# A change to a kernel

A Trainium2 kernel in Tile for eight cores. Each change is traced through the code before it is run; then its result is given, and at the end why.

## The inputs

From the reference program:

~~~python
D_MODEL = 2048
BATCH = 1
SEQ = 256
DEPTH = 1
SG_GROUPS = 8
SG_GROUP_DIM = 128
SG_WIDTH = SG_GROUPS * SG_GROUP_DIM
SG_CHUNK = 128
N_HEADS = 8
N_KV_HEADS = 2
HEAD_DIM = 128
Q_PER_KV = N_HEADS // N_KV_HEADS
Q_WIDTH = N_HEADS * HEAD_DIM
KV_WIDTH = N_KV_HEADS * HEAD_DIM
WINDOW = 128
BLOCK = 128
ROPE_THETA = 500000.0
ROT_DIM = HEAD_DIM // 4
N_BRANCHES = 2
D_FF = 5632
CONV_WIDTH = 3
EPS = 1e-6
MASK_VALUE = -1e30
IN_WIDTH = 2 * SG_WIDTH + Q_WIDTH + 2 * KV_WIDTH + N_BRANCHES * D_MODEL
kernel_name = "hybrid_sgmlp_swa_sink_convffn_block"
_drawn_inputs = setup_float32
def setup_float32(seed: int = 0) -> dict:
    key = jax.random.key(0)
    ks = jax.random.split(key, 20)
    f32 = jnp.float32
    def nrm(k, shape, scale):
        return jax.random.normal(k, shape, f32) * scale
    def gain(k, n):
        return 1.0 + 0.05 * jax.random.normal(k, (DEPTH, n), f32)
    return {
        "x": nrm(ks[0], (BATCH, SEQ, D_MODEL), 1.0),
        "norm_mix_pre": gain(ks[1], D_MODEL),
        "w_in": nrm(ks[2], (DEPTH, D_MODEL, IN_WIDTH), D_MODEL ** -0.5),
        "sg_ln_g": gain(ks[3], SG_WIDTH),
        "sg_ln_b": nrm(ks[4], (DEPTH, SG_WIDTH), 0.02),
        "sg_w": nrm(ks[5], (DEPTH, SG_GROUPS, SG_CHUNK, SG_CHUNK), SG_CHUNK ** -0.5),
        "sg_b": 1.0 + nrm(ks[6], (DEPTH, SG_GROUPS, SG_CHUNK), 0.05),
        "attn_sink": nrm(ks[7], (DEPTH, N_HEADS), 1.0),
        "w_branch_a": nrm(ks[8], (DEPTH, SG_WIDTH, D_MODEL), SG_WIDTH ** -0.5),
        "w_branch_b": nrm(ks[9], (DEPTH, Q_WIDTH, D_MODEL), Q_WIDTH ** -0.5),
        "w_out": nrm(ks[10], (DEPTH, D_MODEL, D_MODEL), D_MODEL ** -0.5),
        "norm_mix_post": gain(ks[11], D_MODEL),
        "norm_ffn_pre": gain(ks[12], D_MODEL),
        "w_up": nrm(ks[13], (DEPTH, D_MODEL, 2 * D_FF), D_MODEL ** -0.5),
        "conv_w": nrm(ks[14], (DEPTH, CONV_WIDTH, 2 * D_FF), CONV_WIDTH ** -0.5),
        "conv_b": nrm(ks[15], (DEPTH, 2 * D_FF), 0.01),
        "w_down": nrm(ks[16], (DEPTH, D_FF, D_MODEL), D_FF ** -0.5),
        "norm_ffn_post": gain(ks[17], D_MODEL),
    }
def setup_float32(seed=0):
    import zlib
    import numpy as np
    out = dict(_drawn_inputs(seed))
    spreads = {}
    factors = {'sg_ln_b': 5.192, 'attn_sink': 42.656, 'conv_b': 6.996}
    for name, (base, spread) in spreads.items():
        noise = np.random.default_rng([zlib.crc32(name.encode()), seed]).standard_normal(out[name].shape)
        drawn = base * np.exp(spread * noise) if base else spread * noise
        out[name] = __import__('jax').numpy.asarray(drawn.astype(out[name].dtype))
    for name, factor in factors.items():
        out[name] = (out[name] * factor).astype(out[name].dtype)
    return out
def setup_inputs():
    return {k: jnp.asarray(v).astype(jnp.bfloat16) for k, v in setup_float32(0).items()}
~~~

## The kernel

This version passes the check below.

~~~python
import numpy as np
from concourse import mybir
import concourse.bass as bass
from concourse.replica_groups import get_cc_xor_peer_info
ALL = ("core_a", "core_b", "hbm")
BF = mybir.dt.bfloat16
F32 = mybir.dt.float32
AF = mybir.ActivationFunctionType
OP = mybir.AluOpType
AX = mybir.AxisListType
ET = mybir.EngineType
P = 128
D = 2048
KD = 16
FF = 5632
FC = 704
EPS = 1e-6
SC = float(128 ** -0.5)
def input_shard_spec():
    return {
        "sg_ln_g": (None, ALL),
        "sg_ln_b": (None, ALL),
        "sg_w": (None, ALL, None, None),
        "sg_b": (None, ALL, None),
        "attn_sink": (None, ALL),
        "w_branch_a": (None, None, ALL),
        "w_branch_b": (None, None, ALL),
        "w_out": (None, None, ALL),
        "norm_mix_post": (None, ALL),
        "w_down": (None, None, ALL),
        "norm_ffn_post": (None, ALL),
    }
def _tables():
    pos = np.arange(256, dtype=np.float32)
    inv = np.float32(500000.0) ** (-np.arange(0, 32, 2, dtype=np.float32) / np.float32(32))
    ang = pos[:, None] * inv[None, :].astype(np.float32)
    cos, sin = np.cos(ang), np.sin(ang)
    base = np.concatenate([cos[:128], sin[:128], cos[128:], sin[128:]], 1)
    rope = np.zeros((8, 128, 66), np.float32)
    for c in range(8):
        rope[c, :, 0:64] = base
        rope[c, :, 64] = c in (0, 2)
        rope[c, :, 65] = c not in (0, 2)
    return rope
def kernel(tc, ins, outs):
    nc = tc.nc
    rope_d = nc.inline_tensor(_tables(), name="const_rope")
    with (
        tc.sbuf_pool(name="sb", bufs=1) as sb,
        tc.psum_pool(name="ps", bufs=1) as psp,
        nc.allow_non_contiguous_dma(reason="column slices"),
        tc.manual_schedule(engines={ET.PE, ET.DVE, ET.Activation, ET.Pool, ET.SP}),
    ):
        _emit(tc, nc, sb, psp, ins, outs, rope_d)
def _emit(tc, nc, sb, psp, ins, outs, rope_d):
    V, A, G, T, S = nc.vector, nc.scalar, nc.gpsimd, nc.tensor, nc.sync
    ds = bass.ds
    def st(shape, dt, name, tag=None):
        return sb.tile(shape, dt, name=name, tag=tag or name)
    PA = [psp.tile([P, 512], F32, name=f"PA{i}") for i in range(4)]
    PB = [psp.tile([P, 512], F32, name=f"PB{i}") for i in range(4)]
    x_r = ins["x"][0].rearrange("(t p) d -> p t d", p=P)
    xt = st([P, 2, D], BF, "xt")
    va = st([32, P], BF, "va")
    lngr = st([1, 2, P], BF, "lngr")
    cb = st([P, 384], BF, "cb")
    ident, mask0, mask1 = cb[:, 0:128], cb[:, 128:256], cb[:, 256:384]
    G.memset(cb[:], 0.0)
    G.affine_select(out=ident, in_=ident, compare_op=OP.not_equal, fill=1.0, base=0, pattern=[[-1, P]], channel_multiplier=1)
    for q in range(4):
        S.dma_start(out=xt[:, :, q * 512:q * 512 + 512], in_=x_r[:, :, q * 512:q * 512 + 512])
    A.dma_start(out=va[0:16, :], in_=ins["norm_mix_pre"][0].rearrange("(r c) -> r c", c=P))
    A.dma_start(out=va[16:32, :], in_=ins["norm_ffn_pre"][0].rearrange("(r c) -> r c", c=P))
    ps_ = S.partition_id()
    pg = G.partition_id()
    pv = V.partition_id()
    warm = st([1, 2], F32, "warm")
    V.memset(warm[:], 0.0)
    A.activation(warm[:], warm[:], AF.Gelu_apprx_tanh)
    onesb = st([P, P], BF, "onesb")
    V.memset(onesb[:], 1.0)
    onesf = st([P, P], F32, "onesf")
    V.memset(onesf[:], 1.0)
    mhalf = st([P, 2], F32, "mhalf")
    V.memset(mhalf[:], -0.5)
    cD = st([P, 2], BF, "cD")
    V.memset(cD[:, 0:1], 1.0 / D)
    V.memset(cD[:, 1:2], 2.0 / D)
    recent = []
    def load(out, in_, depth=3, after=None):
        b = S.dma_start(out=out, in_=in_)
        if after is not None:
            tc.add_manual_dep(b.ins, after.ins.name, mybir.DependencyInfo(mybir.DependencyClass.Sync, mybir.DependencyReason.DATA), reason="load after")
        if len(recent) >= depth:
            tc.add_manual_dep(b.ins, recent[-depth].ins.name, mybir.DependencyInfo(mybir.DependencyClass.Sync, mybir.DependencyReason.DATA), reason="load depth")
        recent.append(b)
    wkv = st([P, KD, 64], BF, "wkv")
    w1 = st([P, KD, 256], BF, "w1")
    wq = st([P, KD, P], BF, "wq")
    lng = st([P, 2, P], BF, "lng")
    sgw = st([P, P], BF, "sgw")
    wg = [st([P, KD, 256], BF, f"wg{b}") for b in range(2)]
    wbr = [st([P, 8, 256], BF, f"wbr{b}") for b in range(2)]
    wo = st([P, KD, 256], BF, "wo")
    g3b = st([P, 256], BF, "g3b")
    win_r = ins["w_in"][0].rearrange("(k p) c -> p k c", p=P)
    wup_r = ins["w_up"][0].rearrange("(k p) c -> p k c", p=P)
    quarters = [slice(j * 4, j * 4 + 4) for j in range(4)]
    for ks in (slice(0, 8), slice(8, 16)):
        load(wkv[:, ks, :], win_r[:, ks, ds(ps_ * 64 + 3072, 64)], 5)
    for ks in quarters:
        load(w1[:, ks, :], win_r[:, ks, ds((ps_ // 2) * 256 - (ps_ % 2) * 1024 + 1024, 256)], 5)
    for ks in quarters:
        load(wq[:, ks, :], win_r[:, ks, ds(ps_ * 128 + 2048, 128)])
    def load_wg(b, qs=quarters):
        for ks in qs:
            load(wg[b][:, ks, :], win_r[:, ks, ds(ps_ * 256 + (3584 + 2048 * b), 256)])
    load_wg(0, quarters[:2])
    S.dma_start(out=sgw[:], in_=ins["sg_w"][0, 0])
    vg = st([4, P], BF, "vg")
    S.dma_start(out=vg[0:2, :], in_=ins["norm_mix_post"][0].rearrange("(r c) -> r c", c=P))
    S.dma_start(out=vg[2:4, :], in_=ins["norm_ffn_pre"][0, ds(ps_ * 256, 256)].rearrange("(r c) -> r c", c=P))
    load_wg(0, quarters[2:])
    load_wg(1)
    sgb = st([1, P], BF, "sgb")
    sinkb = st([P, 1], BF, "sinkb")
    for b, n in ((1, "w_branch_b"), (0, "w_branch_a")):
        for ks in quarters[:2]:
            load(wbr[b][:, ks, :], ins[n][0].rearrange("(k p) c -> p k c", p=P)[:, ks, :])
    for ks in quarters:
        load(wo[:, ks, :], ins["w_out"][0].rearrange("(k p) c -> p k c", p=P)[:, ks, :], 3)
    wupA = st([P, KD, 2, 256], BF, "wupA")
    def load_wupA(q, after=(None, None)):
        ks = quarters[q]
        for g_ in range(2):
            load(wupA[:, ks, g_, :], wup_r[:, ks, ds(ps_ * FC + g_ * FF, 256)], 3, after[g_])
    load_wupA(0)
    wupB0 = st([P, 4, 2, 448], BF, "wupB0", "xt")
    wupB1 = st([P, 12, 2, 448], BF, "wupB1")
    def wB(k, g_, c):
        return wupB0[:, k, g_, c] if k < 4 else wupB1[:, k - 4, g_, c]
    def load_wupB():
        for k0 in range(0, 16, 2):
            for g_ in range(2):
                o = wupB0[:, k0:k0 + 2, g_, :] if k0 < 4 else wupB1[:, k0 - 4:k0 - 2, g_, :]
                load(o, wup_r[:, k0:k0 + 2, ds(ps_ * FC + (256 + g_ * FF), 448)], 3 if k0 < 4 else 4)
    rtab = st([P, 2, 2, 64], F32, "rtab")
    rt = st([P, 66], F32, "rt")
    G.dma_start(out=rt[:], in_=rope_d[ds(pg, 1), :, :].rearrange("o p c -> (o p) c"))
    A.dma_start(out=lngr[:, 0, :], in_=ins["sg_ln_g"][0:1, :])
    A.dma_start(out=lngr[:, 1, :], in_=ins["sg_ln_b"][0:1, :])
    A.dma_start(out=sgb[:], in_=ins["sg_b"][0])
    A.dma_start(out=sinkb[:], in_=ins["attn_sink"][0:1, 0:1].partition_broadcast(P))
    flat = "p r t c -> p r (t c)"
    rk = st([P, 8, 2, 64], BF, "rk")
    rs = st([P, 8, 2, 2], F32, "rs")
    aTa = st([P, 8, 256], BF, "aTa")
    bTx = st([P, 9, 256], BF, "bTx")
    bTa = bTx[:, 0:8, :]
    ma = [st([P, 8, 2, P], BF, f"ma{h}") for h in range(2)]
    sfb = [st([P, 8, 3], F32, f"sfb{h}") for h in range(2)]
    yaf = [st([P, 8, 128], F32, f"ya{h}") for h in range(2)]
    sa = [st([P, 8, 1], F32, f"sa{h}") for h in range(2)]
    sbb = [st([P, 8, 2], F32, f"sbb{h}") for h in range(2)]
    acta1 = st([P, 8, 2, 256], BF, "acta1")
    acta2 = st([P, 8, 2, 256], BF, "acta2")
    yav = [t[:].bitcast(BF)[:, :, 0:256] for t in yaf]
    uv = st([P, 2, 2, P], BF, "uv")
    shared = [t[:] for t in [uv, rk, rs, aTa, bTx, *ma, *yaf, *sa, *sbb, *sfb, acta1, acta2]]
    with tc.collective(replica_groups=[list(range(8))], shared_outs=shared, sems=28) as cc:
        sems = iter(cc.sems)
        def ag(dst, src, pat="R p f -> S p R f"):
            sem = next(sems)
            inc = cc.remote_dma_broadcast_einops(dst, src, remote_sem=sem, repeat=pat)
            cc.wait_inc(sem, inc, acquire=[dst])
        def swap_uv():
            sem, sent = next(sems), next(sems)
            incs = set()
            for arm in tc.SwitchCoreId([ET.Pool]):
                par = arm.logical % 2
                peer = get_cc_xor_peer_info(arm.logical, 1, node_id_4=arm.node_id_4)
                cc.remote_dma(uv[:, par], ge[:, 1 - par], remote_sem=sem, local_sem=sent, pid=peer.peer_pid, routing_id=peer.peer_routing_id, dma_engine_mask=peer.peer_dma_mask)
                n = bin(peer.peer_dma_mask).count("1")
                incs.add(n)
            (n,) = incs
            cc.wait_inc(sem, n, acquire=[uv[:]])
            return lambda: cc.wait_inc(sent, n, acquire_for_writing=[ge[:]], block_collective=True)
        def rsq(out, in_):
            G.tensor_tensor(out, in_, mhalf[0:in_.shape[0], 0:in_.shape[1]], OP.pow)
        def rowbc(dst_ps, r_col, name):
            dg = st([P, P], F32, name, "dg" + name[-1])
            V.tensor_scalar(dg[:], identf[:], r_col, None, OP.mult)
            return lambda: T.matmul(dst_ps, onesf[:], dg[:], start=True, stop=True)
        rtv = rt[:, 0:64].rearrange("p (t s c) -> p t s c", t=2, s=2)
        for t in range(2):
            G.tensor_copy(rtab[:, t, 0, 0:32].rearrange("p (a c) -> p a c", a=2), rtv[:, t, 0:1, :].to_broadcast([P, 2, 16]))
        G.tensor_scalar(rtab[:, :, 0, 32:48], rtv[:, :, 1, :], -1.0, None, OP.mult)
        G.tensor_copy(rtab[:, :, 0, 48:64], rtv[:, :, 1, :])
        G.tensor_scalar(rtab[:, :, 1, :], rtab[:, :, 0, :], rt[:, 64:65], None, OP.mult)
        G.tensor_scalar(rtab[:, :, 1, 0:32], rtab[:, :, 1, 0:32], rt[:, 65:66], None, OP.add)
        G.affine_select(out=mask0, in_=mask0, compare_op=OP.is_ge, fill=-1e30, base=0, pattern=[[-1, P]], channel_multiplier=1)
        G.affine_select(out=mask1, in_=mask1, compare_op=OP.is_ge, fill=-1e30, base=0, pattern=[[1, P]], channel_multiplier=-1)
        sx4 = st([P, 2, 2], F32, "sx4")
        jk = [st([P, 2, 2, 256], F32, "jka"), st([P, 2, 2, 256], F32, "jkb")]
        for c in range(2):
            for t in range(2):
                A.activation(jk[t][:].rearrange("p a b c -> p (a b c)").bitcast(BF)[:, c * 1024:(c + 1) * 1024], xt[:, t, c * 1024:(c + 1) * 1024], AF.Square, accum_out=sx4[:, t, c:c + 1])
        for _ in range(18):
            T.matmul(PB[2][:, 0:128], onesb[:], onesb[:], start=True, stop=True)
        gps = PB[3][:, 0:16].bitcast(BF)
        T.transpose(gps, va[:], ident[0:32, 0:32])
        gc = st([P, 32], F32, "gc")
        V.tensor_copy(gc[:], gps)
        g0c, g2c = gc[:, 0:16], gc[:, 16:32]
        identf = st([P, P], F32, "identf")
        V.tensor_copy(identf[:], ident)
        hT = st([P, KD, 256], BF, "hT")
        xg2 = st([P, KD, 256], BF, "xg2")
        sx = st([P, 2], F32, "sx")
        mx = st([P, 2], F32, "mx")
        rx = st([P, 2], F32, "rx")
        xps = []
        for q in range(4):
            xp = PA[q][:].bitcast(BF).rearrange("p (k c) -> p k c", k=4)
            xps.append(xp)
            for k in range(4):
                for t in range(2):
                    kk = q * 4 + k
                    T.transpose(xp[:, k, t * 128:(t + 1) * 128], xt[:, t, kk * 128:(kk + 1) * 128], ident)
            for k in range(4):
                V.tensor_scalar(hT[:, q * 4 + k, :], xp[:, k, :], g0c[:, q * 4 + k:q * 4 + k + 1], None, OP.mult)
            if q < 2:
                for k in range(4):
                    A.mul(xg2[:, q * 4 + k, :], xp[:, k, :], g2c[:, q * 4 + k:q * 4 + k + 1])
        G.tensor_tensor(sx[:], sx4[:, :, 0], sx4[:, :, 1], OP.add)
        G.tensor_scalar(mx[:], sx[:], 1.0 / D, EPS, OP.mult, OP.add)
        rsq(rx[:], mx[:])
        rxb = rx[:].unsqueeze(2)
        kvp = PB[0][:, 0:128].rearrange("p (t c) -> p t c", t=2)
        zp = [PB[1][:, 0:256], PB[2][:, 0:256]]
        def zpass(ks):
            for k in ks:
                for t in range(2):
                    T.matmul(zp[t], hT[:, k, t * 128:(t + 1) * 128], w1[:, k, :], start=(k == 0), stop=(k == KD - 1))
        for t in range(2):
            for k in range(KD):
                T.matmul(kvp[:, t, :], hT[:, k, t * 128:(t + 1) * 128], wkv[:, k, :], start=(k == 0), stop=(k == KD - 1))
                if t == 0 and k in (13, 15):
                    zpass([(k - 13) // 2])
        xo = st([P, 2, 256], BF, "xo")
        V.tensor_copy(xo[:], xt[:, :, ds(pv * 256, 256)])
        t1 = st([P, 2, 2, 32], F32, "t1")
        t2 = st([P, 2, 2, 32], F32, "t2")
        kvs = st([P, 2, 64], BF, "kvs")
        qb = st([P, 2, P], BF, "qb")
        V.tensor_tensor(rtab[:], rtab[:], rx[:].unsqueeze(2).unsqueeze(3).to_broadcast([P, 2, 2, 64]), OP.mult)
        V.tensor_tensor(t1[:, :, 1, :], kvp[:, :, 0:32], rtab[:, :, 1, 0:32], OP.mult)
        V.tensor_tensor(t2[:, :, 1, 0:16], kvp[:, :, 16:32], rtab[:, :, 1, 32:48], OP.mult)
        V.tensor_tensor(t2[:, :, 1, 16:32], kvp[:, :, 0:16], rtab[:, :, 1, 48:64], OP.mult)
        V.tensor_tensor(kvs[:, :, 32:64], kvp[:, :, 32:64], rxb.to_broadcast([P, 2, 32]), OP.mult)
        V.tensor_tensor(kvs[:, :, 0:32], t1[:, :, 1, :], t2[:, :, 1, :], OP.add)
        ag(rk[:], kvs[:], "R p t f -> S p R t f")
        for q in range(2, 4):
            for k in range(4):
                V.tensor_scalar(xg2[:, q * 4 + k, :], xps[q][:, k, :], g2c[:, q * 4 + k:q * 4 + k + 1], None, OP.mult)
        rb = [rowbc(PB[3][:, 256 + t * 128:384 + t * 128], rx[:, t:t + 1], f"dgx{t}") for t in range(2)]
        sinkf = st([P, 2], F32, "sinkf")
        V.tensor_copy(sinkf[:, 0:1], sinkb[:])
        V.tensor_scalar(sinkf[:, 1:2], sinkb[:], -1.0, None, OP.mult)
        zpass(range(2, KD))
        rbc = st([P, 256], F32, "rbc")
        ge = st([P, 2, 2, P], BF, "ge")
        lst = st([P, 2, 2], F32, "lst")
        junk = st([P, 256], BF, "junk")
        for t in range(2):
            A.activation(ge[:, :, t, :], zp[t].rearrange("p (r c) -> p r c", r=2), AF.Gelu_apprx_tanh, scale=rx[:, t:t + 1], accum_out=lst[:, t, 0:1])
        for t in range(2):
            A.activation(junk[:].rearrange("p (r c) -> p r c", r=2), ge[:, :, t, :], AF.Square, accum_out=lst[:, t, 1:2])
        A.activation(warm[:], mhalf[0:1, :], AF.Exp)
        V.tensor_copy(uv[:, ds(pv % 2, 1)].rearrange("p o t c -> p (o t) c"), ge[:, ds(pv % 2, 1)].rearrange("p o t c -> p (o t) c"))
        swapped = swap_uv()
        ag(rs[:], lst[:], "R p t f -> S p R t f")
        qp = [PA[t][:, 0:128] for t in range(2)]
        for t in range(2):
            for k in range(KD):
                T.matmul(qp[t], hT[:, k, t * 128:(t + 1) * 128], wq[:, k, :], start=(k == 0), stop=(k == KD - 1))
        def qrope(t):
            V.tensor_tensor(t1[:, t, 0, :], qp[t][:, 0:32], rtab[:, t, 0, 0:32], OP.mult)
            V.tensor_tensor(t2[:, t, 0, 0:16], qp[t][:, 16:32], rtab[:, t, 0, 32:48], OP.mult)
            V.tensor_tensor(t2[:, t, 0, 16:32], qp[t][:, 0:16], rtab[:, t, 0, 48:64], OP.mult)
            V.tensor_scalar(qb[:, t, 32:128], qp[t][:, 32:128], rx[:, t:t + 1], None, OP.mult)
        kq = st([P, 2, 2, 64], BF, "kq")
        vv = st([P, 2, 2, 64], BF, "vv")
        hb = (pv // 4) * 2
        qrope(0)
        V.tensor_copy(kq[:].rearrange("p t r c -> p r t c"), rk[:, ds(hb, 2), :, :])
        V.tensor_copy(vv[:].rearrange("p t r c -> p r t c"), rk[:, ds(hb + 4, 2), :, :])
        qrope(1)
        V.tensor_tensor(qb[:, :, 0:32], t1[:, :, 0, :], t2[:, :, 0, :], OP.add)
        kT = st([P, 256], BF, "kT")
        gb0 = [PA[2], PA[3]]
        gb1 = [[PB[1], PB[2]], [PA[0], PB[0]]]
        gmm = [(dt, k) for k in range(KD) for dt in range(2)]
        def gates(n):
            for _ in range(n):
                dt, k = gmm.pop(0)
                T.matmul(gb0[dt][:, 0:256], wg[0][:, k, dt * 128:(dt + 1) * 128], hT[:, k, :], start=(k == 0), stop=(k == KD - 1))
        def gates1(h):
            for k in range(KD):
                for dt in range(2):
                    T.matmul(gb1[h][dt][:, 0:128], wg[1][:, k, dt * 128:(dt + 1) * 128], hT[:, k, h * 128:(h + 1) * 128], start=(k == 0), stop=(k == KD - 1))
        kTp = PB[0][:, 128:256].bitcast(BF)
        for t in range(2):
            T.transpose(kTp[:, t * 128:(t + 1) * 128], kq[:, t].rearrange("p r c -> p (r c)"), ident)
        V.tensor_copy(kT[:], kTp)
        gates(4)
        for f in rb:
            f()
        V.tensor_copy(rbc[:], PB[3][:, 256:512])
        qTp = PB[3][:, 0:128].bitcast(BF)
        for t in range(2):
            T.transpose(qTp[:, t * 128:(t + 1) * 128], qb[:, t, :], ident)
        gates(4)
        qT = st([P, 256], BF, "qT")
        V.tensor_copy(qT[:], qTp)
        sp = PB[1][:].rearrange("p (h c) -> p h c", h=2)
        for h in range(2):
            T.matmul(sp[:, h, :], qT[:, h * 128:(h + 1) * 128], kT[:], start=True, stop=False)
            T.matmul(sp[:, h, (1 - h) * 128:(2 - h) * 128], ident, mask0 if h == 0 else mask1, start=False, stop=True)
        wTp = PB[2][:, 0:64].bitcast(BF)
        T.transpose(wTp, sgw[:], ident)
        lnp = PB[0][:, 256:512]
        T.matmul(lnp, onesb[0:1, :], lngr[:].rearrange("o a c -> o (a c)"), start=True, stop=True)
        gates(16)
        rm = st([P, 2], F32, "rm")
        V.tensor_reduce(rm[:], sp, AX.X, OP.max)
        nm = st([P, 2], F32, "nm")
        V.tensor_scalar(nm[:], rm[:], -SC, sinkf[:, 1:2], OP.mult, OP.min)
        es = st([P, 2], F32, "es")
        V.tensor_scalar(es[:], nm[:], sinkf[:, 0:1], None, OP.add)
        wT = st([P, P], BF, "wT")
        A.copy(wT[:], wTp)
        A.copy(lng[:].rearrange("p a c -> p (a c)"), lnp)
        pr = st([P, 2, 256], BF, "pr")
        dn = st([P, 2], F32, "dn")
        for h in range(2):
            A.activation(pr[:, h, :], sp[:, h, :], AF.Exp, bias=nm[:, h:h + 1], scale=SC, accum_out=dn[:, h:h + 1])
        ee = st([P, 2], F32, "ee")
        A.activation(ee[:], es[:], AF.Exp)
        ln = st([P, 2, 2], F32, "ln")
        V.tensor_reduce(ln[:], rs[:].rearrange("p (a b) t s -> p b t s a", b=2)[:, 0], AX.X, OP.add)
        V.tensor_scalar(ln[:], ln[:], 1.0 / 1024, None, OP.mult)
        mu2 = st([P, 2], F32, "mu2")
        V.tensor_tensor(mu2[:], ln[:, :, 0], ln[:, :, 0], OP.mult)
        var = st([P, 2], F32, "var")
        V.scalar_tensor_tensor(var[:], ln[:, :, 1], EPS, mu2[:], OP.add, OP.subtract)
        rl = st([P, 2], F32, "rl")
        rsq(rl[:], var[:])
        uTp = PB[2][:, 64:192].bitcast(BF)
        for t in range(2):
            T.transpose(uTp[:, t * 128:(t + 1) * 128], uv[:, 1, t, :], ident)
        uT = st([P, 256], BF, "uT")
        A.copy(uT[:], uTp)
        V.tensor_tensor(dn[:], dn[:], ee[:], OP.add)
        V.reciprocal(dn[:], dn[:])
        for h in range(2):
            V.tensor_scalar(pr[:, h, :], pr[:, h, :], dn[:, h:h + 1], None, OP.mult)
        vn = st([P, 2, P], BF, "vn")
        for t in range(2):
            V.tensor_scalar(vn[:, t, :], uv[:, 0, t, :], ln[:, t, 0:1], rl[:, t:t + 1], OP.subtract, OP.mult)
        V.tensor_tensor(vn[:], vn[:], lng[:, 0:1, :].to_broadcast([P, 2, P]), OP.mult)
        V.tensor_tensor(vn[:], vn[:], lng[:, 1:2, :].to_broadcast([P, 2, P]), OP.add)
        pTp = PB[3][:, 0:256].bitcast(BF).rearrange("p (h k c) -> p h k c", h=2, k=2)
        for h in range(2):
            for kt in range(2):
                T.transpose(pTp[:, h, kt, :], pr[:, h, kt * 128:(kt + 1) * 128], ident)
        pTs = st([P, 2, 2, P], BF, "pTs")
        A.copy(pTs[:], pTp)
        gates(4)
        vz = PB[0][:, 0:256].rearrange("p (t c) -> p t c", t=2)
        for t in range(2):
            T.matmul(vz[:, t, :], vn[:, t, :], wT[:], start=True, stop=False)
            T.matmul(vz[:, t, :], onesb[0:1, :], sgb[:], start=False, stop=True)
        bp = PA[1][:, 0:256].rearrange("p (h c) -> p h c", h=2)
        for h in range(2):
            for kt in range(2):
                T.matmul(bp[:, h, :], vv[:, kt].rearrange("p r c -> p (r c)"), pTs[:, h, kt, :], start=(kt == 0), stop=(kt == 1))
        gates(len(gmm))
        aT = st([P, 256], BF, "aT")
        V.tensor_tensor(aT[:], vz.rearrange("p t c -> p (t c)"), uT[:], OP.mult)
        swapped()
        ag(aTa[:], aT[:])
        bT = st([P, 256], BF, "bT")
        A.copy(bT[:], bp.rearrange("p h c -> p (h c)"))
        ag(bTa, bT[:])
        vb = st([4, P], BF, "vb")
        vx = st([5, 2, 4, P], BF, "vx")
        for gv_, off in ((0, 0), (1, FF)):
            G.dma_start(out=vx[:, gv_, 0:3, :], in_=ins["conv_w"][0, :, ds(pg * FC + off, 640)].rearrange("j (r c) -> r j c", c=P))
            G.dma_start(out=vx[:, gv_, 3, :], in_=ins["conv_b"][0, ds(pg * FC + off, 640)].rearrange("(r c) -> r c", c=P))
            G.dma_start(out=vb[0:3, gv_ * 64:gv_ * 64 + 64], in_=ins["conv_w"][0, :, ds(pg * FC + (off + 640), 64)])
            G.dma_start(out=vb[3:4, gv_ * 64:gv_ * 64 + 64], in_=ins["conv_b"][0:1, ds(pg * FC + (off + 640), 64)])
        th = [st([P, 2, 256], BF, f"th{b}") for b in range(2)]
        zgt = st([P, 2, 2, 256], F32, "zgt", "jkb")
        for dt in range(2):
            V.tensor_tensor(zgt[:, 0, dt], gb0[dt][:, 0:256], rbc[:], OP.mult)
        A.activation(th[0][:], zgt[:, 0], AF.Tanh, scale=0.5)
        def tanh1(h):
            hs = slice(h * 128, (h + 1) * 128)
            for dt in range(2):
                V.tensor_tensor(zgt[:, 1, dt, hs], gb1[h][dt][:, 0:128], rbc[:, hs], OP.mult)
            A.activation(th[1][:, :, hs], zgt[:, 1, :, hs], AF.Tanh, scale=0.5)
        gates1(0)
        xoT = PA[0][:, 0:256].bitcast(BF).rearrange("p (d c) -> p d c", d=2)
        vgp = PA[0][:, 256:258].bitcast(BF)
        T.transpose(vgp, vg[:], ident[0:4, 0:4])
        for dt in range(2):
            for t in range(2):
                T.transpose(xoT[:, dt, t * 128:(t + 1) * 128], xo[:, t, dt * 128:(dt + 1) * 128], ident)
        tanh1(0)
        vc = st([P, 56], F32, "vc")
        V.memset(vc[:], 0.0)
        V.tensor_copy(vc[:, 0:4], vgp)
        g1o, g2o = vc[:, 0:2], vc[:, 2:4]
        g12 = st([P, 2], F32, "g12")
        V.tensor_tensor(g12[:], g1o, g2o, OP.mult)
        xg1 = st([P, 2, 256], BF, "xg1")
        V.tensor_tensor(xg1[:], xoT, g1o.unsqueeze(2).to_broadcast([P, 2, 256]), OP.mult)
        wdt = [st([P, 3, 5, 256], BF, "wd0", "wg0"), st([P, 3, 5, 256], BF, "wd1", "wg1"), st([P, 9, 256], BF, "wd2", "w1"), st([P, 1, 5, 256], BF, "wd3", "wq")]
        wdh = wdt[2][:, 5:9]
        wds = [wdt[0][:, 0], wdt[0][:, 1], wdt[0][:, 2], wdt[1][:, 0], wdt[1][:, 1], wdt[1][:, 2], wdt[2][:, 0:5], wdt[3][:, 0]]
        gbt = st([P, 2, 2, 2, P], F32, "gbt", "jka")
        brb = [[[PA[1], PB[3]], [PB[1], PB[2]]], [[PA[1], PB[3]], [PA[2], PA[3]]]]
        m = [st([P, 2, P], BF, f"m{h}") for h in range(2)]
        def branch(b, src, h, dt):
            hs = slice(h * 128, (h + 1) * 128)
            p_ = brb[h][b][dt][:, hs]
            for r in range(8):
                T.matmul(p_, wbr[b][:, r, dt * 128:(dt + 1) * 128], src[:, r, hs], start=(r == 0), stop=(r == 7))
            V.scalar_tensor_tensor(gbt[:, h, b, dt, :], th[b][:, dt, hs], 1.0, p_, OP.add, OP.mult)
        for h in range(2):
            if h == 1:
                gates1(1)
                tanh1(1)
            for dt in range(2):
                branch(0, aTa, h, dt)
            for dt in range(2):
                branch(1, bTa, h, dt)
                mlast = V.tensor_tensor(m[h][:, dt, :], gbt[:, h, 0, dt, :], gbt[:, h, 1, dt, :], OP.add)
                ag(ma[h][:, :, dt, :], m[h][:, dt, :])
        yb = [[PA[2][:, 0:128], PA[3][:, 0:128]], [PB[1][:, 0:128], PB[2][:, 0:128]]]
        spq = [PB[0][:, 0:4], PB[3][:, 0:4]]
        ss = [st([P, 4], F32, f"ss{h}") for h in range(2)]
        q1 = [st([P, 2, P], BF, f"q1{h}", f"m{h}") for h in range(2)]
        q2 = [st([P, 2, P], BF, f"q2{h}") for h in range(2)]
        q3 = [st([P, 2, P], BF, f"q3{h}") for h in range(2)]
        y1 = [st([P, 2, P], BF, f"y1{h}") for h in range(2)]
        y2 = [st([P, 2, P], BF, f"y2{h}") for h in range(2)]
        sr = [st([P, 4], F32, f"sr{h}") for h in range(2)]
        m1 = [st([P, 1], F32, f"m1{h}") for h in range(2)]
        r1 = [st([P, 1], F32, f"r1{h}") for h in range(2)]
        e1 = [st([P, 1], F32, f"e1{h}") for h in range(2)]
        r2 = [st([P, 1], F32, f"r2{h}") for h in range(2)]
        r1b = [st([P, P], BF, f"r1b{h}") for h in range(2)]
        r2b = st([P, 256], F32, "r2b")
        mvt = st([P, 2, KD, P], BF, "mvt", "hT")
        rpb = [PB[0][:, 128:256], PB[3][:, 128:256]]
        rp2 = [PA[0][:, 256:384], PB[0][:, 256:384]]
        spr = [PB[0][:, 0:4], PA[1][:, 256:260]]
        def wout(h, half, n=0):
            for dt in range(2):
                for r in range(8):
                    T.matmul(yb[h][dt], wo[:, 2 * r + half, dt * 128:(dt + 1) * 128], ma[h][:, r, half, :], start=(half == 0 and r == 0), stop=(half == 1 and r == 7))
        def ysum(h, j, q, c):
            sp_ = spr[h] if j else spq[h]
            for dt in range(2):
                T.matmul(sp_[:, j:j + 1], q[:, dt, :], cD[:, c:c + 1], start=(dt == 0), stop=(dt == 1))
        def y_first(h):
            for dt in range(2):
                A.activation(q1[h][:, dt, :], yb[h][dt], AF.Square)
                if h == 0:
                    V.tensor_scalar(y2[h][:, dt, :], yb[h][dt], g12[:, dt:dt + 1], None, OP.mult)
            if h == 1:
                for dt in range(2):
                    A.mul(y2[h][:, dt, :], yb[h][dt], g12[:, dt:dt + 1])
        def keep_warm(n):
            for _ in range(n):
                T.matmul(PA[1][:, 256:384], onesb[:], onesb[:], start=True, stop=True)
        def y_send(h):
            ysum(h, 0, q1[h], 0)
            V.tensor_scalar(ss[h][:, 0:1], spq[h][:, 0:1], 4 * EPS / 8, None, OP.add)
            ag(sa[h][:], ss[h][:, 0:1])
            ag(yav[h].rearrange("p r (t c) -> p r t c", t=2), y2[h][:], "R p t f -> S p R t f")
        def y_second(h):
            for dt in range(2):
                A.activation(q3[h][:, dt, :], yb[h][dt], AF.Square, scale=g1o[:, dt:dt + 1])
                b = V.tensor_tensor(q2[h][:, dt, :], yb[h][dt], xg1[:, dt, h * 128:(h + 1) * 128], OP.mult)
            for dt in range(2):
                A.mul(y1[h][:, dt, :], yb[h][dt], g1o[:, dt:dt + 1])
            return b
        def send_s(h):
            ysum(h, 1, q2[h], 1)
            ysum(h, 2, q3[h], 0)
            V.tensor_copy(ss[h][:, 1:3], spr[h][:, 1:3])
            ag(sbb[h][:], ss[h][:, 1:3])
        def row1(h):
            V.tensor_reduce(m1[h][:], sa[h][:].rearrange("p r s -> p s r"), AX.X, OP.add)
            rsq(r1[h][:], m1[h][:])
        def row1b(h):
            return rowbc(rpb[h], r1[h][:], f"dg1{h}")
        def mv_a(h, gs, rb_=None):
            rb_ = r1b[h][:] if rb_ is None else rb_
            for r0, n in gs:
                yv = yav[h][:, r0:r0 + n, :].rearrange("p r (t c) -> p r t c", t=2)
                V.tensor_tensor(mvt[:, h, 2 * r0:2 * (r0 + n), :].rearrange("p (r t) c -> p r t c", t=2), yv, rb_.unsqueeze(1).unsqueeze(2).to_broadcast([P, n, 2, P]), OP.mult)
        def mv_b(h, gs):
            for r0, n in gs:
                ks = slice(2 * r0, 2 * (r0 + n))
                V.tensor_tensor(mvt[:, h, ks, :], mvt[:, h, ks, :], xg2[:, ks, h * 128:(h + 1) * 128], OP.add)
        def row2(h):
            V.tensor_reduce(sr[h][:, 1:3], sbb[h][:].rearrange("p r s -> p s r"), AX.X, OP.add)
            V.scalar_tensor_tensor(e1[h][:], sr[h][:, 2:3], r1[h][:], sr[h][:, 1:2], OP.mult, OP.add)
            V.tensor_scalar(e1[h][:], e1[h][:], r1[h][:], mx[:, h:h + 1], OP.mult, OP.add)
            rsq(r2[h][:], e1[h][:])
        def row2d(h):
            return rowbc(rp2[h], r2[h][:], f"dg2{h}")
        def row2c(h):
            V.tensor_copy(r2b[:, h * 128:(h + 1) * 128], rp2[h])
        wout(0, 0)
        wout(0, 1)
        y_first(0)
        y_send(0)
        first = y_second(0)
        vps = PA[0][:, 0:32].bitcast(BF)
        T.transpose(vps[:, 4:8], vb[:], ident[0:4, 0:4])
        for i in range(8):
            T.transpose(vps[:, 8 + i * 6:13 + i * 6], vx[:, i // 4, i % 4, :], ident[0:5, 0:5])
        V.tensor_copy(vc[:, 4:8], vps[:, 4:8])
        V.tensor_copy(vc[:, 8:56].rearrange("p (a b) -> p a b", b=6)[:, :, 0:5], vps[:, 8:56].rearrange("p (a b) -> p a b", b=6)[:, :, 0:5])
        load_wupA(1, (mlast, first))
        load_wupA(2)
        load_wupA(3)
        load_wupB()
        for r in range(8):
            load(wds[r], ins["w_down"][0, r * FC:r * FC + 640, :].rearrange("(i p) c -> p i c", p=P))
        wout(1, 0)
        wout(1, 1)
        y_first(1)
        row1(0)
        f0 = row1b(0)
        f0()
        g1_, g2_, g3_ = ((0, 1), (1, 1)), ((2, 2), (4, 2)), ((6, 2),)
        mv_a(0, g1_[:1], rpb[0])
        y_send(1)
        keep_warm(7)
        mv_b(0, g1_[:1])
        A.copy(r1b[0][:], rpb[0])
        mv_a(0, g1_[1:])
        mv_b(0, g1_[1:])
        mv_a(0, g2_[:1])
        mv_b(0, g2_[:1])
        send_s(0)
        row1(1)
        mv_a(0, g2_[1:])
        mv_b(0, g2_[1:])
        f1 = row1b(1)
        mv_a(0, g3_)
        mv_b(0, g3_)
        up1 = st([P, 2, 2, 258], BF, "up1")
        up2 = st([P, 2, 2, 258], BF, "up2")
        up3 = st([P, 3, 258], BF, "up3")
        for u_ in (up1[:].rearrange("p a b c -> p (a b) c"), up2[:].rearrange("p a b c -> p (a b) c"), up3[:]):
            G.memset(u_[:, :, 0:1], 0.0)
            G.memset(u_[:, :, 257:258], 0.0)
        def wcol(gv_, j, i):
            o = 4 + j if i == 5 else 8 + (gv_ * 4 + j) * 6 + i
            return vc[:, o:o + 1]
        def conv(dst, src, gv_, i, lo, n):
            A.activation(dst, src[:, lo + 1:lo + 1 + n], AF.Identity, bias=wcol(gv_, 3, i), scale=wcol(gv_, 1, i))
            V.scalar_tensor_tensor(dst, src[:, lo:lo + n], wcol(gv_, 0, i), dst, OP.mult, OP.add)
            V.scalar_tensor_tensor(dst, src[:, lo + 2:lo + 2 + n], wcol(gv_, 2, i), dst, OP.mult, OP.add)
        def glu2(up, i0, lo, n, name, dst):
            cv = st([P, 2, 2, 256], BF, name + "c", "cv")
            for gv_ in range(2):
                for j in range(2):
                    conv(cv[:, gv_, j, 0:n], up[:, gv_, j, :], gv_, i0 + j, lo, n)
            gl = st([P, 2, 256], BF, name + "g", "gl")
            A.activation(gl[:, :, 0:n], cv[:, 0, :, 0:n], AF.Gelu_apprx_tanh)
            ac = st([P, 2, 256], BF, name + "a")
            b = V.tensor_tensor(ac[:, :, 0:n], gl[:, :, 0:n], cv[:, 1, :, 0:n], OP.mult)
            ag(dst[:, :, :, lo:lo + n], ac[:, :, 0:n], "R p i f -> S p R i f")
            return b
        wmix = st([P, KD, P], BF, "wmix", "wbr0")
        bank1 = [PA, PB]
        def block1(h, extra):
            for k in range(KD):
                for j in range(4):
                    T.matmul(bank1[h][j][:, 0:128], wupA[:, k, j // 2, (j % 2) * 128:(j % 2) * 128 + 128], mvt[:, h, k, :], start=(k == 0), stop=(k == KD - 1))
                if k in extra:
                    extra[k]()
        def mid0():
            f1()
            A.copy(r1b[1][:], rpb[1])
            mv_a(1, g1_)
            mv_b(1, g1_)
            row2(0)
            y_second(1)
            mid.append(row2d(0))
            mv_a(1, g2_)
            mv_b(1, g2_)
        mid = []
        block1(0, {8: mid0})
        def mid1():
            mid[0]()
            send_s(1)
            mv_a(1, g3_)
            row2c(0)
            mv_b(1, g3_)
            for j in range(4):
                V.tensor_tensor(up1[:, j // 2, j % 2, 1:129], bank1[0][j][:, 0:128], r2b[:, 0:128], OP.mult)
        block1(1, {3: mid1})
        glu2(up1[:], 0, 0, 127, "b1h0", acta1[:])
        row2(1)
        f3 = row2d(1)
        for g_ in range(2):
            G.tensor_copy(wmix[:, 0:4, g_ * 64:g_ * 64 + 64], wupB0[:, :, g_, 384:448])
            G.tensor_copy(wmix[:, 4:16, g_ * 64:g_ * 64 + 64], wupB1[:, :, g_, 384:448])
        mva = [mvt[:, :, k, :] for k in range(KD)]
        for k in range(KD):
            for j in range(2):
                for g_ in range(2):
                    T.matmul(bank1[0][g_ * 2 + j][:, 0:256], wB(k, g_, slice(j * 128, (j + 1) * 128)), mva[k], start=(k == 0), stop=(k == KD - 1))
            if k == 7:
                f3()
                row2c(1)
                for j in range(4):
                    V.tensor_tensor(up1[:, j // 2, j % 2, 129:257], bank1[1][j][:, 0:128], r2b[:, 128:256], OP.mult)
                glu2(up1[:], 0, 127, 129, "b1h1", acta1[:])
        for j in (0, 2, 1, 3):
            V.tensor_tensor(up2[:, j // 2, j % 2, 1:257], bank1[0][j][:, 0:256], r2b[:], OP.mult)
        c2a = glu2(up2[:], 2, 0, 256, "c2", acta2[:])
        for u in range(2):
            load(wdh[u * 64:u * 64 + 64], ins["w_down"][0].rearrange("(j u q) c -> u q j c", u=2, q=FC)[u, 640:704], 5, c2a)
        load(g3b[:], ins["norm_ffn_post"][0:1, :].partition_broadcast(P), 5, c2a)
        x2s = []
        def residual():
            for h in range(2):
                xp2 = PA[1 + h][:, 256:384].bitcast(BF)
                for dt in range(2):
                    T.transpose(xp2[:, dt * 128:(dt + 1) * 128], y1[h][:, dt, :], ident)
                x2 = st([P, 256], BF, f"x2{h}")
                V.scalar_tensor_tensor(x2[:], xp2, r1[h][:], xo[:, h, :], OP.mult, OP.add)
                x2s.append(x2)
        for k in range(KD):
            for g_ in range(2):
                T.matmul(bank1[1][g_][:, 0:256], wB(k, g_, slice(256, 384)), mva[k], start=(k == 0), stop=(k == KD - 1))
            T.matmul(bank1[1][2][:, 0:256], wmix[:, k, :], mva[k], start=(k == 0), stop=(k == KD - 1))
            if k == 8:
                residual()
        for j in range(3):
            V.tensor_tensor(up3[:, j, 1:257], bank1[1][j][:, 0:256], r2b[:], OP.mult)
        cv3 = st([P, 3, 256], BF, "cv3")
        for j in range(3):
            conv(cv3[:, j, :], up3[:, j, :], j % 2, 5 if j == 2 else 4, 0, 256)
        gl3 = st([P, 2, 256], BF, "gl3")
        ac3 = st([P, 2, 256], BF, "ac3")
        A.activation(gl3[:, 0, :], cv3[:, 0, :], AF.Gelu_apprx_tanh)
        V.tensor_tensor(ac3[:, 0, :], gl3[:, 0, :], cv3[:, 1, :], OP.mult)
        ag(aTa[:], ac3[:, 0, :])
        A.activation(gl3[64:128, 1, :], cv3[0:64, 2, :], AF.Gelu_apprx_tanh)
        V.tensor_tensor(ac3[64:128, 1, :], gl3[64:128, 1, :], cv3[64:128, 2, :], OP.mult)
        V.tensor_tensor(ac3[0:64, 1, :], gl3[64:128, 1, :], cv3[64:128, 2, :], OP.mult)
        ag(bTx[64:128, 0:8, :], ac3[64:128, 1, :])
        ag(bTx[0:64, 1:9, :], ac3[0:64, 1, :])
        fp = [[PA[0][:, 0:256]], [PA[1][:, 0:128], PA[2][:, 0:128]]]
        cols = [[slice(0, 256)], [slice(0, 128), slice(128, 256)]]
        fgs = [st([P, 256], F32, "fgs0", "ge"), st([P, 256], F32, "fgs1", "xg1")]
        sq = [st([P, 3], F32, f"sq{h}") for h in range(2)]
        G.memset(sq[0][:, 1:2], 0.0)
        for h in range(2):
            G.memset(sq[h][:, 2:3], EPS / 8)
        def down(h, i, r):
            hs = slice(h * 128, (h + 1) * 128)
            for d, p_ in enumerate(fp[h]):
                T.matmul(p_, (acta1, acta2)[i // 2][:, r, i % 2, hs], wds[r][:, i, cols[h][d]], start=(i == 0 and r == 0), stop=False)
        def last(h):
            hs = slice(h * 128, (h + 1) * 128)
            for d, p_ in enumerate(fp[h]):
                for r in range(8):
                    T.matmul(p_, aTa[:, r, hs], wds[r][:, 4, cols[h][d]], start=False, stop=False)
                for j in range(4):
                    T.matmul(p_, bTx[:, 2 * j + 1, hs], wdh[:, j, cols[h][d]], start=False, stop=(j == 3))
                A.activation(junk[:, cols[h][d]], p_, AF.Square, scale=float(D ** -0.5), accum_out=sq[h][:, d:d + 1])
                V.tensor_tensor(fgs[h][:, cols[h][d]], p_, g3b[:, cols[h][d]], OP.mult)
            ag(sfb[h][:], sq[h][:])
        def finish(h, parts):
            f_ = st([P, 1], F32, f"fs{h}")
            r3 = st([P, 1], F32, f"r3{h}")
            o = st([P, 256], BF, f"o{h}")
            V.tensor_reduce(f_[:], sfb[h][:], AX.XY, OP.add)
            rsq(r3[:], f_[:])
            b = V.scalar_tensor_tensor(o[:], fgs[h][:], r3[:], x2s[h][:], OP.mult, OP.add)
            for u in range(parts):
                ps = slice(u * P // parts, (u + 1) * P // parts)
                ag(yav[h][ps], o[ps])
            return b
        def store(h, u, after=None):
            b = S.dma_start(out=outs[0][0, h * 128 + u * 64:h * 128 + u * 64 + 64, :].rearrange("p (r c) -> p r c", r=8), in_=yav[h][u * 64:u * 64 + 64])
            if after is not None:
                tc.add_manual_dep(b.ins, after.ins.name, mybir.DependencyInfo(mybir.DependencyClass.Sync, mybir.DependencyReason.DATA), reason="store after")
        for r in range(8):
            for h, i in ((0, 0), (0, 1), (1, 0), (1, 1)):
                down(h, i, r)
        for i in (2, 3):
            for r in range(8):
                down(0, i, r)
        last(0)
        for i in (2, 3):
            for r in range(8):
                down(1, i, r)
        finish(0, 1)
        last(1)
        store(0, 0)
        b = finish(1, 2)
        store(0, 1, b)
        store(1, 0)
        store(1, 1)
~~~

## The check

Each version is built for the chip and then run in the instruction-level simulator with its race detector on. The run must end, and the outputs must be finite and agree with the reference within bounds. A version can fail by a data race, a semaphore race, a deadlock, NaN or inf, wrong values, a read of memory that it has not written, or a refusal by the build. The simulator fills memory that was never written with NaN and refuses most reads of bytes that still belong to an earlier tile. Tile gives a tile its slot at its first write; tiles of one tag take their slots in the order in which the code first writes them, while other ready work may be reordered; a deadlock over slots is found when the kernel is built.

## Change 1, to the kernel above

~~~diff
--- before.py
+++ after.py
@@ -87,7 +87,7 @@
     V.memset(cD[:, 0:1], 1.0 / D)
     V.memset(cD[:, 1:2], 2.0 / D)
     recent = []
-    def load(out, in_, depth=3, after=None):
+    def load(out, in_, depth=4, after=None):
         b = S.dma_start(out=out, in_=in_)
         if after is not None:
             tc.add_manual_dep(b.ins, after.ins.name, mybir.DependencyInfo(mybir.DependencyClass.Sync, mybir.DependencyReason.DATA), reason="load after")
@@ -313,14 +313,11 @@
         for t in range(2):
             T.transpose(kTp[:, t * 128:(t + 1) * 128], kq[:, t].rearrange("p r c -> p (r c)"), ident)
         V.tensor_copy(kT[:], kTp)
-        gates(4)
-        for f in rb:
-            f()
-        V.tensor_copy(rbc[:], PB[3][:, 256:512])
-        qTp = PB[3][:, 0:128].bitcast(BF)
+        gates(6)
+        qTp = PB[2][:, 256:384].bitcast(BF)
         for t in range(2):
             T.transpose(qTp[:, t * 128:(t + 1) * 128], qb[:, t, :], ident)
-        gates(4)
+        gates(2)
         qT = st([P, 256], BF, "qT")
         V.tensor_copy(qT[:], qTp)
         sp = PB[1][:].rearrange("p (h c) -> p h c", h=2)
@@ -331,13 +328,29 @@
         T.transpose(wTp, sgw[:], ident)
         lnp = PB[0][:, 256:512]
         T.matmul(lnp, onesb[0:1, :], lngr[:].rearrange("o a c -> o (a c)"), start=True, stop=True)
-        gates(16)
+        for f in rb:
+            f()
+        gates(12)
+        ln = st([P, 2, 2], F32, "ln")
+        V.tensor_reduce(ln[:], rs[:].rearrange("p (a b) t s -> p b t s a", b=2)[:, 0], AX.X, OP.add)
+        V.tensor_scalar(ln[:], ln[:], 1.0 / 1024, None, OP.mult)
+        mu2 = st([P, 2], F32, "mu2")
+        V.tensor_tensor(mu2[:], ln[:, :, 0], ln[:, :, 0], OP.mult)
+        var = st([P, 2], F32, "var")
+        V.scalar_tensor_tensor(var[:], ln[:, :, 1], EPS, mu2[:], OP.add, OP.subtract)
+        rl = st([P, 2], F32, "rl")
+        rsq(rl[:], var[:])
         rm = st([P, 2], F32, "rm")
         V.tensor_reduce(rm[:], sp, AX.X, OP.max)
         nm = st([P, 2], F32, "nm")
         V.tensor_scalar(nm[:], rm[:], -SC, sinkf[:, 1:2], OP.mult, OP.min)
         es = st([P, 2], F32, "es")
         V.tensor_scalar(es[:], nm[:], sinkf[:, 0:1], None, OP.add)
+        vn = st([P, 2, P], BF, "vn")
+        for t in range(2):
+            V.tensor_scalar(vn[:, t, :], uv[:, 0, t, :], ln[:, t, 0:1], rl[:, t:t + 1], OP.subtract, OP.mult)
+        V.tensor_tensor(vn[:], vn[:], lng[:, 0:1, :].to_broadcast([P, 2, P]), OP.mult)
+        V.tensor_tensor(vn[:], vn[:], lng[:, 1:2, :].to_broadcast([P, 2, P]), OP.add)
         wT = st([P, P], BF, "wT")
         A.copy(wT[:], wTp)
         A.copy(lng[:].rearrange("p a c -> p (a c)"), lnp)
@@ -347,29 +360,16 @@
             A.activation(pr[:, h, :], sp[:, h, :], AF.Exp, bias=nm[:, h:h + 1], scale=SC, accum_out=dn[:, h:h + 1])
         ee = st([P, 2], F32, "ee")
         A.activation(ee[:], es[:], AF.Exp)
-        ln = st([P, 2, 2], F32, "ln")
-        V.tensor_reduce(ln[:], rs[:].rearrange("p (a b) t s -> p b t s a", b=2)[:, 0], AX.X, OP.add)
-        V.tensor_scalar(ln[:], ln[:], 1.0 / 1024, None, OP.mult)
-        mu2 = st([P, 2], F32, "mu2")
-        V.tensor_tensor(mu2[:], ln[:, :, 0], ln[:, :, 0], OP.mult)
-        var = st([P, 2], F32, "var")
-        V.scalar_tensor_tensor(var[:], ln[:, :, 1], EPS, mu2[:], OP.add, OP.subtract)
-        rl = st([P, 2], F32, "rl")
-        rsq(rl[:], var[:])
         uTp = PB[2][:, 64:192].bitcast(BF)
         for t in range(2):
             T.transpose(uTp[:, t * 128:(t + 1) * 128], uv[:, 1, t, :], ident)
         uT = st([P, 256], BF, "uT")
         A.copy(uT[:], uTp)
+        V.tensor_copy(rbc[:], PB[3][:, 256:512])
         V.tensor_tensor(dn[:], dn[:], ee[:], OP.add)
         V.reciprocal(dn[:], dn[:])
         for h in range(2):
             V.tensor_scalar(pr[:, h, :], pr[:, h, :], dn[:, h:h + 1], None, OP.mult)
-        vn = st([P, 2, P], BF, "vn")
-        for t in range(2):
-            V.tensor_scalar(vn[:, t, :], uv[:, 0, t, :], ln[:, t, 0:1], rl[:, t:t + 1], OP.subtract, OP.mult)
-        V.tensor_tensor(vn[:], vn[:], lng[:, 0:1, :].to_broadcast([P, 2, P]), OP.mult)
-        V.tensor_tensor(vn[:], vn[:], lng[:, 1:2, :].to_broadcast([P, 2, P]), OP.add)
         pTp = PB[3][:, 0:256].bitcast(BF).rearrange("p (h k c) -> p h k c", h=2, k=2)
         for h in range(2):
             for kt in range(2):
~~~

### Trace

1. Hunks, in order.
 - `load` default `depth` goes 3 to 4: DMA ordering edges on the SP queue only.
 - The `rb` matmuls (PB[3] columns 256:512) and the `rbc` copy leave their old place. `qTp` moves from PB[3] 0:128 to PB[2] 256:384. Gate counts there become 6 and 2.
 - `gates(16)` becomes the two `rb` calls plus `gates(12)`. The `ln`, `mu2`, `var`, `rl` chain moves up, ahead of `rm`.
 - The four-op `vn` block (two subtract/mult, two `lng` ops) moves up, after `es` and ahead of `A.copy(wT...)` and `A.copy(lng...)`.
 - The `rbc` copy lands after `A.copy(uT[:], uTp)`; the old `ln` and `vn` blocks go.

2. Depth. `tc.add_manual_dep(b.ins, recent[-depth].ins.name, ...)` now reaches four loads back, guarded by `len(recent) >= depth`. The first default-depth call is wq's: 2 wkv and 4 w1 loads precede it, so `recent[-4]` is w1 quarter 0. At the last wds load, `recent[-4]` is four loads earlier. An edge always points backwards, so no cycle arises. Each load writes its own tile region, and consumers depend on the tile itself, so the data do not depend on the depth.

3. Gate count. `gmm` holds 16*2 = 32. Before: 4+4+16+4 = 28, with 4 left to `gates(len(gmm))`. After: 6+2+12+4 = 24, with 8 left. The final call pops them all, so k = 15 with `stop` is issued before `gb0` is read into `zgt`. This closes.

4. Does `qTp` in PB[2] 256:384 clash? It is 128 fp32 columns seen as 256 bf16. Bank PB[2] held `zp[1]` at 0:256, read by the `ge` activations, traced earlier. `wTp` uses 0:64 and `uTp` 64:192, so columns are disjoint. The transposes pair even runs of 128 bf16, aligned. They clear the bank's written bits, as the Trainium skill says of 2-byte transposes, but no accumulation is open in PB[2] then: `zpass` ended at k = 15, and `gb1[0][1]` in PB[2] begins later. `qT` is copied out by V. Tile orders same-bank pairs of different engines. No fault.

5. PB[3]. The `rb` matmuls write 256:512 with `start=True, stop=True`, from `dg` tiles of tags dg0 and dg1, whose next users (`dg10`, `dg11`) come much later. `rbc` is read from 256:512 before `pTp` is traced into 0:256, and transposes clear bits, not data outside their outputs. The first reader of `rbc` is the `zgt` multiply, further down. This closes.

6. The moved `ln` chain reads `rs`, delivered by `ag(rs[:], ...)` with its `wait_inc(... acquire=[dst])`, traced earlier. `lst` is complete there. `rsq` runs on G with `mhalf`, set at the top. V's `vn` op waits for G's `rl`; G waits only for V's `var`, earlier on V. No cycle. `uv` was acquired in `swap_uv`.

7. Now the operands of the moved `vn` lines. `V.tensor_tensor(vn[:], vn[:], lng[:, 0:1, :].to_broadcast([P, 2, P]), OP.mult)` reads `lng`. Who writes `lng`? It is declared as `lng = st([P, 2, P], BF, "lng")`. The A-queue DMAs fill `lngr`, a different one-partition tile; `lnp` in PB[0] 256:512 is its broadcast. The only line that writes `lng` is `A.copy(lng[:].rearrange("p a c -> p (a c)"), lnp)`, which now follows both reads, at `lng[:, 0:1]` and `lng[:, 1:2]`. Its tag is its own name with one buffer, and no loop visits this code twice, so no earlier trip supplies a value.

8. Could dependency tracking rescue this? Edges follow the order of the trace: a read before the write gets no read-after-write edge from the later copy; the copy instead becomes a write-after-read successor of V's ops. So A waits for V, and V does not wait for A. In the old order the copy came first and V waited on it. No later V line recomputes `vn`: the next use is `T.matmul(vz[:, t, :], vn[:, t, :], wT[:], ...)`. The read is therefore of bytes never written on every schedule. `lng` also has no slot then, since a slot comes at the first write.

9. Remainder: `pr`, `dn` and `ee` keep their order. `A.copy(wT...)` reads `wTp`, still intact, as `uTp` takes other columns. Nothing else found.

10. Weighing: only step 7 is a fault, and it is certain. The forecast is a read of the unwritten tile `lng`, refused as such. Less likely, the missing slot surfaces as a build refusal or deadlock, or NaN is what gets reported, passing through `vn` into `aT`.

Verdict before the run: it reads memory that it has not written, or goes out of bounds (chance of passing: 2 in 100).

### Result

The version read memory that it had not written, or went out of bounds.

~~~text
concourse.bass_interp.WorkerFailure: Worker process crashed during simulation: 1 (exit code 1), 3 (exit code 1), 4 (exit code 1), 7 (exit code 1)
Worker 1 raised RuntimeError: Attempt to read data for sbuf tensor lng_145 (id: 18) accessed memory that's uninitialized
(The other workers' errors are in this exception's `raised`, and on stderr.)
~~~

## Trying a fix

Step 7 found this fault: `lng_145` in worker 1's message is the tile `lng`, uninitialized when the moved `vn` multiply reads it. The repair traces `A.copy(lng[:]...)` ahead of the `vn` block, which keeps the early normalisation the change wanted.

~~~diff
--- before.py
+++ after.py
@@ -347,4 +347,5 @@
         es = st([P, 2], F32, "es")
         V.tensor_scalar(es[:], nm[:], sinkf[:, 0:1], None, OP.add)
+        A.copy(lng[:].rearrange("p a c -> p (a c)"), lnp)
         vn = st([P, 2, P], BF, "vn")
         for t in range(2):
@@ -354,5 +355,4 @@
         wT = st([P, P], BF, "wT")
         A.copy(wT[:], wTp)
-        A.copy(lng[:].rearrange("p a c -> p (a c)"), lnp)
         pr = st([P, 2, 256], BF, "pr")
         dn = st([P, 2], F32, "dn")
~~~

The copy is then the first write of `lng` in the trace, so both `lng` reads wait for it. Its source `lnp` is written by a matmul traced earlier, and nothing before it on the scalar queue waits for a later vector line, so no cycle appears. The remaining risk is a second fault hidden by the first, in the new `qTp` columns or the load depth of 4; steps 2 and 4 hold, so it looks small. Chance of passing: 90 in 100.

The patched version passed the check.

The run confirms that tracing the `lng` copy ahead of the `vn` block is enough, and that no second fault showed in this check; the patched version was not run on a chip. The patch cures the fault and keeps every move of the change, though the copy of `lng` now precedes that of `wT`. By the same rule, moving the two `lng` lines below the old copy should also mend it, though no run tried that. The depth and `qTp` hunks had no run alone.

## Why change 1 failed

Dependencies come from the access history in code order: a read that precedes the only write gets no wait on it, and the later write is ordered behind the read instead. The two runs bear this out. Before the change the `vn` lines stood after the copy, so V waited for A. A chip would be harmed too: `vn` would be scaled and shifted by whatever the bytes held.

The trace in hindsight. Step 7 decided it, and step 8 rightly showed that no edge could reverse the order. Step 8's "`lng` also has no slot then" is drawn from the slot rule, and the result does not confirm it: the build went through, and the run reported uninitialized memory, not a missing slot. That also settles step 10's doubt: neither build refusal, deadlock nor a NaN report came first. Both statements of step 2 about `recent[-4]` hold, as do the gate counts of step 3, and the patched version passed with both hunks in place.

To carry over. When a block is moved ahead of other lines, on its own engine or another, list every tile it reads and find each one's writer in the new code order; a read waits only for writes that the code has before it.
